# A change to a kernel

A Trainium2 kernel in raw Bass for eight cores. Each change is traced through the code before it is run; then its result is given, and at the end why.

## The inputs

From the reference program:

~~~python
D_MODEL = 1024
BATCH = 8
SEQ = 2048
DEPTH = 1
PLE_DIM = 256
POOL_WIDTH = D_MODEL // 2
POOL_GROUPS = 4
POOL_GROUP_DIM = POOL_WIDTH // POOL_GROUPS
POOL_WINDOWS = (2, 4, 8, 16)
SB_HEAD_DIM = 64
SB_HEADS = (D_MODEL // 2) // SB_HEAD_DIM
SB_WIDTH = SB_HEADS * SB_HEAD_DIM
Q_BLOCK = 128
N_BRANCHES = 2
OFF_Q = POOL_WIDTH
OFF_K = OFF_Q + SB_WIDTH
OFF_V = OFF_K + SB_WIDTH
OFF_GATE = OFF_V + SB_WIDTH
IN_WIDTH = OFF_GATE + N_BRANCHES * D_MODEL
N_GROUPS = 4
EXPERTS_PER_GROUP = 8
TOP_K_IN_GROUP = 2
D_EXPERT = D_MODEL // 2
LN_EPS = 1e-5
DEEPNORM_ALPHA = (2.0 * DEPTH) ** 0.25
DEEPNORM_BETA = (8.0 * DEPTH) ** -0.25
def setup_inputs(seed: int = 0) -> dict:
    key = jax.random.key(seed)
    ks = jax.random.split(key, 24)
    L, D = DEPTH, D_MODEL
    def nrm(k, shape, scale):
        return jax.random.normal(k, shape, jnp.float32) * scale
    col_scale = jnp.concatenate([
        jnp.ones((POOL_WIDTH + 2 * SB_WIDTH,), jnp.float32),
        jnp.full((SB_WIDTH,), DEEPNORM_BETA, jnp.float32),
        jnp.ones((N_BRANCHES * D,), jnp.float32)])
    return {
        "x": nrm(ks[0], (BATCH, SEQ, D), 1.0),
        "p": nrm(ks[1], (DEPTH, BATCH, SEQ, PLE_DIM), 1.0),
        "w_in": nrm(ks[2], (L, D, IN_WIDTH), D ** -0.5) * col_scale,
        "w_pool": nrm(ks[3], (L, POOL_GROUPS, POOL_GROUP_DIM, POOL_GROUP_DIM), POOL_GROUP_DIM ** -0.5),
        "pool_scale": 1.0 + nrm(ks[4], (L, POOL_WIDTH), 0.1),
        "w_pu": nrm(ks[5], (L, POOL_WIDTH, D), DEEPNORM_BETA * POOL_WIDTH ** -0.5),
        "w_au": nrm(ks[6], (L, SB_WIDTH, D), DEEPNORM_BETA * SB_WIDTH ** -0.5),
        "w_o": nrm(ks[7], (L, D, D), DEEPNORM_BETA * D ** -0.5),
        "ln1_g": 1.0 + nrm(ks[8], (L, D), 0.02),
        "ln1_b": nrm(ks[9], (L, D), 0.02),
        "w_rg": nrm(ks[10], (L, D, N_GROUPS), D ** -0.5),
        "b_rg": nrm(ks[11], (L, N_GROUPS), 0.01),
        "w_re": nrm(ks[12], (L, N_GROUPS, D, EXPERTS_PER_GROUP), D ** -0.5),
        "b_re": nrm(ks[13], (L, N_GROUPS, EXPERTS_PER_GROUP), 0.01),
        "w_eg": nrm(ks[14], (L, N_GROUPS, EXPERTS_PER_GROUP, D, D_EXPERT), DEEPNORM_BETA * D ** -0.5),
        "w_eu": nrm(ks[15], (L, N_GROUPS, EXPERTS_PER_GROUP, D, D_EXPERT), DEEPNORM_BETA * D ** -0.5),
        "w_ed": nrm(ks[16], (L, N_GROUPS, EXPERTS_PER_GROUP, D_EXPERT, D), DEEPNORM_BETA * D_EXPERT ** -0.5),
        "w_pg": nrm(ks[17], (L, D, D), D ** -0.5),
        "w_pp": nrm(ks[18], (L, PLE_DIM, D), DEEPNORM_BETA * PLE_DIM ** -0.5),
        "ln2_g": 1.0 + nrm(ks[19], (L, D), 0.02),
        "ln2_b": nrm(ks[20], (L, D), 0.02),
    }
~~~

## The kernel

This version passes the check below. Parts that the changes do not touch are left out, as marked.

~~~python
import numpy as np
from contextlib import ExitStack
import concourse.bass as bass
import concourse.mybir as mybir
from concourse.bass_utils import run_bass_kernel_spmd
F32 = mybir.dt.float32
BF16 = mybir.dt.bfloat16
AF = mybir.ActivationFunctionType
ALU = mybir.AluOpType
AX = mybir.AxisListType
S = 2048
D = 1024
NT = S // 128
ALPHA = 2.0 ** 0.25
EPS = 1e-5
# ... lines 16 to 27 stand in the diff
T_K = T_ONE + 32
T_E = T_K + 32
# ... lines 30 to 36 stand in the diff
        return nc.dram_tensor(name, list(shape), F32, kind="ExternalInput").ap()
    x_d = din("x", [S, D])
    pT_d = din("pT", [256, S])
    win_d = din("w_in", [D, 4096])
# ... lines 41 to 49 left out
    weg_d = din("w_eg", [NEXP * 128, 4096])
    weu_d = din("w_eu", [NEXP * 128, 4096])
    wed_d = din("w_ed", [NEXP * 128, 4096])
# ... lines 53 to 59 left out
    xs_dram = nc.dram_tensor("xsorted", [NROW, D], BF16).ap()
    ys_dram = nc.dram_tensor("ysorted", [NROW, D], F32).ap()
    acc_dram = nc.dram_tensor("accum", [S, D], F32).ap()
    out_d = nc.dram_tensor("out", [S, D], F32, kind="ExternalOutput").ap()
    with ExitStack() as es:
        arena = es.enter_context(nc.sbuf_tensor("arena", [128, ARENA_KB * 256], F32))
        ps = es.enter_context(nc.psum_tensor("ps", [128, 4096], F32))
        def sem(name):
            return es.enter_context(nc.semaphore(name))
        def R(kb, nkb, dt=F32):
            a = arena[:, int(kb * 256):int((kb + nkb) * 256)]
            return a if dt == F32 else a.bitcast(dt)
        def bank(b, n=1):
            return ps[:, b * 512:(b + n) * 512]
        def k3(ap, k):
            return ap.rearrange("p (k n) -> p k n", k=k)
        ident = R(0, 0.5)
# ... lines 77 to 81 left out
        g_bc = R(3, 4)
        b_bc = R(7, 4)
# ... lines 84 to 86 left out
        XT = k3(R(14, 32, BF16), 8)
# ... lines 88 to 90 left out
        QT = k3(R(78, 16, BF16), 4)
# ... lines 92 to 108 left out
        tabs = R(12.25, 0.75)[:, 0:NTAB]
        idbf = R(13, 0.25, BF16)
        zt = R(176, 2, BF16)
        MG = k3(R(78, 32, BF16), 8)
# ... lines 113 to 121 left out
        xr = [R(46, 4), R(50, 4)]
        rbufs = [R(54, 4), R(58, 4)]
# ... lines 124 to 131 stand in the diff
        sgb = [R(202, 2), R(204, 2)]
        RA, RB = R(46, 2), R(48, 2)
# ... lines 134 to 157 stand in the diff
        d_xs = [sem("d_xs0"), sem("d_xs1")]
# ... lines 159 to 200 left out
        s_y = sem("s_y")
# ... lines 202 to 215 left out
        s_pg = sem("s_pg")
        s_pp = sem("s_pp")
        s_sgb = sem("s_sgb")
        s_tb = sem("s_tb")
        s_acc = sem("s_acc")
# ... lines 221 to 225 left out
        s_idx = sem("s_idx")
        s_zt = sem("s_zt")
        d_z = sem("d_z")
        d_sc = sem("d_sc")
# ... lines 230 to 237 stand in the diff
        s_g = sem("s_g")
        s_u = sem("s_u")
        s_sg = sem("s_sg")
        s_h = sem("s_h")
        s_dn = sem("s_dn")
        s_ya = sem("s_ya")
# ... lines 244 to 261 stand in the diff
        for n in range(80):
# ... lines 263 to 275 left out
        UN = [(h, hf, kb) for h in range(8) for hf in range(2) for kb in range(8 * hf + 7, -1, -1)]
# ... lines 277 to 279 left out
        FIRST = [kb == 8 * hf + 7 for (h, hf, kb) in UN]
# ... lines 281 to 283 left out
        nFILL = [sum(FILL[:u]) for u in range(NU + 1)]
# ... lines 285 to 290 stand in the diff
            sp.dma_start(out=ident, in_=ident_d).then_inc(d_ident, 16)
            sp.dma_start(out=cstf, in_=cst_d).then_inc(d_cst, 16)
            sp.dma_start(out=pscale, in_=pscale_d).then_inc(d_misc, 16)
            sp.dma_start(out=g_bc, in_=ln1g_d.partition_broadcast(128)).then_inc(d_misc, 16)
            sp.dma_start(out=b_bc, in_=ln1b_d.partition_broadcast(128)).then_inc(d_misc, 16)
# ... lines 296 to 308 left out
            sp.wait_ge(s_wbf, 2)
# ... lines 310 to 323 stand in the diff
            for i in range(NT + 2):
# ... lines 325 to 328 left out
                if i >= 2:
                    t = i - 2
                    sp.wait_ge(s_acc, 2 * t + 2)
                    sp.dma_start(out=acc_dram[t * 128:(t + 1) * 128, :], in_=x1bs[t % 3]).then_inc(d_acc[t % 3], 16)
# ... lines 333 to 367 stand in the diff
            for i in range(NT):
# ... lines 369 to 373 left out
                for k in range(8):
                    ins = pe.transpose(out=ps[:, b * 1024 + k * 128: b * 1024 + (k + 1) * 128], in_=xs[b][:, k * 128:(k + 1) * 128], identity=ident)
                ins.then_inc(s_xtp, 1)
# ... lines 377 to 381 left out
            def proj(n, w, m, tc):
                free_bank(n)
                for k in range(8):
                    ins = pe.matmul(bank(n % 8), lhsT=w[:, k, m * 128:(m + 1) * 128], rhs=XT[:, k, tc * 512:(tc + 1) * 512], start=(k == 0), stop=(k == 7))
# ... lines 386 to 494 left out
            def heads(i):
# ... lines 496 to 504 left out
                for k in range(8):
                    ins = pe.matmul(ps[:, 2048:2084], lhsT=x1Tfs[b][:, k, :], rhs=wr_sb[:, k, :], start=(k == 0), stop=(k == 7))
                ins.then_inc(s_lg, 1)
                for hh in (1, 0):
                    if hh == 0:
                        pe.wait_ge(s_log, i + 1)
                    for k in range(8):
                        ins = pe.matmul(bank(4 + hh), lhsT=XTt[b][:, k, :], rhs=wpg_bf[:, k, hh * 512:(hh + 1) * 512], start=(k == 0), stop=(k == 7))
# ... lines 513 to 515 left out
                    for k in range(2):
                        ins = pe.matmul(bank(6 + hh), lhsT=pT[:, k, i * 128:(i + 1) * 128], rhs=wpp_bf[:, k, hh * 512:(hh + 1) * 512], start=(k == 0), stop=(k == 1))
                    ins.then_inc(s_pp, 1)
# ... lines 519 to 525 left out
            pe.wait_ge(s_mask, 1)
# ... lines 527 to 582 stand in the diff
                act.wait_ge(s_xtp, i + 1)
                act.copy(out=XT[:, 0:4, i * 128:(i + 1) * 128], in_=k3(bank(2 * (i % 2)), 4)).then_inc(s_xta, 1)
# ... lines 585 to 625 left out
            def weights(u):
# ... lines 627 to 631 left out
                act.activation(out=Ab[zb][:, c0:], in_=PBp[:, c0:], func=AF.Exp, scale=-1.0).then_inc(s_a, 1)
            for it in range(NU + 1):
                if it < NU:
# ... lines 635 to 641 stand in the diff
                if it >= 2:
# ... lines 643 to 645 left out
            for it in range(NT + 2):
                if 1 <= it <= NT:
                    i = it - 1
                    act.wait_ge(s_x1, i + 1)
                    act.copy(out=X1B[:, i, :], in_=x1bs[i % 3]).then_inc(s_xb, 1)
                if it < NT:
                    i = it
                    st = STT[:, i, :]
# ... lines 654 to 664 left out
                if 1 <= it <= NT:
                    i = it - 1
                    act.wait_ge(s_t1, i + 1)
                    if i >= 2:
                        act.wait_ge(s_pg, 2 * (i - 1))
                    act.copy(out=XTt[i % 2][:, 0:4, :], in_=k3(bank(2), 4)).then_inc(s_ta, 1)
                    act.wait_ge(s_td, 2 * i + 1)
                    act.copy(out=XTt[i % 2][:, 4:8, :], in_=k3(bank(3), 4)).then_inc(s_ta, 1)
            act.wait_ge(s_ex, 1)
# ... lines 674 to 711 stand in the diff
                dve.wait_ge(s_xtp, i + 1)
# ... lines 713 to 789 left out
            def scale_and_bias(st, i, rstd, nb):
                v, t, y, q = st[:, 4:5], st[:, 5:6], st[:, 6:7], st[:, 7:8]
                n = 9 * i
                def then(ins):
                    nonlocal n
                    n += 1
                    ins.then_inc(rstd, 1)
                    dve.wait_ge(rstd, n)
                then(dve.tensor_scalar(out=v, in0=st[:, 1:2], scalar1=EPS, scalar2=None, op0=ALU.add))
                then(dve.tensor_scalar(out=t.bitcast(I32), in0=v.bitcast(I32), scalar1=1, scalar2=None, op0=ALU.logical_shift_right))
                then(dve.tensor_scalar(out=y.bitcast(I32), in0=t.bitcast(I32), scalar1=-1.0, scalar2=float(0x5f3759df), op0=ALU.mult, op1=ALU.add))
                for c in (3.0, 12.0, 768.0):
                    then(dve.scalar_tensor_tensor(out=q, in0=y, scalar=y, in1=v, op0=ALU.mult, op1=ALU.mult))
                    then(dve.scalar_tensor_tensor(out=y, in0=q, scalar=c, in1=y, op0=ALU.subtract, op1=ALU.mult))
                dve.scalar_tensor_tensor(out=st[:, 3:4], in0=st[:, 0:1], scalar=2.0 ** -13, in1=y, op0=ALU.mult, op1=ALU.mult)
                dve.tensor_scalar(out=st[:, 2:3], in0=y, scalar1=-2.0 ** -13, scalar2=None, op0=ALU.mult).then_inc(nb, 1)
# ... lines 806 to 849 left out
            def chain(ins):
                ins.then_inc(s_q, 1)
                nq[0] += 1
                dve.wait_ge(s_q, nq[0])
# ... lines 854 to 906 left out
            ov, ovi, df = RS[:, 0:32], RS[:, 704:736], RS[:, 736:768]
# ... lines 908 to 910 left out
            cmp_ = RA[:, 0:32 * NTHR].rearrange("p (e j) -> p e j", j=NTHR)
            chain(dve.tensor_tensor(out=cmp_, in0=cnt.unsqueeze(2).to_broadcast([128, 32, NTHR]), in1=tabrow(12, NTHR, 32), op=ALU.is_gt))
# ... lines 913 to 921 stand in the diff
            chain(dve.tensor_tensor(out=four(RA), in0=four(RB), in1=gm4, op=ALU.mult))
            chain(dve.tensor_tensor(out=four(RD), in0=four(RA), in1=by_group(mk1), op=ALU.mult))
            chain(dve.reduce_sum(out=gm, in_=RD.rearrange("p (t e) -> p t e", t=T), axis=AX.X))
            chain(dve.tensor_tensor(out=four(RE_), in0=four(RA), in1=by_group(mk2), op=ALU.mult))
            chain(dve.reduce_sum(out=m1, in_=RE_.rearrange("p (t e) -> p t e", t=T), axis=AX.X))
            chain(dve.tensor_copy(out=idx1, in_=gm))
            chain(dve.tensor_copy(out=idx2, in_=m1))
            dve.tensor_copy(out=RS[:, 0:1], in_=RS[:, 0:1]).then_inc(s_idx, 1)
            half = (NOV + 1) // 2
            for a in range(0, NOV, half):
                n = min(half, NOV - a)
                c3 = RA[:, 0:n * 32].rearrange("p (j e) -> p j e", e=32)
# ... lines 934 to 989 stand in the diff
            pool.tensor_copy(out=cbf_flat, in_=cstf[:, 0:384]).then_inc(s_cbf, 1)
            pool.wait_ge(d_ident, 16)
            pool.tensor_copy(out=idbf, in_=ident).then_inc(s_cbf, 1)
# ... lines 993 to 1063 left out
            for it in range(len(GATES)):
                pair, cc, tc = GATES[it]
                tb = etmp[it % 2]
                pool.wait_ge(s_gm, 2 * it + 2)
                pool.tensor_tensor(out=MG[:, pair * 4 + cc, tc * 512:(tc + 1) * 512], in0=tb[2], in1=tb[3], op=ALU.add).then_inc(s_mg, 1)
# ... lines 1069 to 1092 stand in the diff
                pool.tensor_tensor(out=x1bs[i % 3], in0=x1bs[i % 3], in1=g_bc, op=ALU.mult).then_inc(s_x1g, 1)
# ... lines 1094 to 1136 stand in the diff
    triU = (j[:, None] >= j[None, :]).astype(np.float32)
    ones = np.ones((128, 128), np.float32)
    mask01 = (j[:, None] < j[None, :]).astype(np.float32)
    rcs = np.zeros((4, 16), np.float32)
# ... lines 1141 to 1143 left out
    return np.ascontiguousarray(np.concatenate([triU, ones, mask01, rcs], axis=1).astype(np.float32))
# ... lines 1145 to 1175 left out
~~~

## The check

Each version is built for the chip and then run in the instruction-level simulator with its race detector on. The run must end, and the outputs must be finite and agree with the reference within bounds. A version can fail by a data race, a semaphore race, a deadlock, NaN or inf, wrong values, a read of memory that it has not written, or a refusal by the build. The simulator fills memory that was never written with NaN and refuses most reads of bytes that still belong to an earlier tile. The race detector takes semaphore waits and drains, with what follows from them, as order. Queue order serves between TensorE's matmuls and transposes, except in the row-tile case below; on another engine it does not order a compute instruction's write after an earlier compute instruction's read, whatever the distance. It also counts as data races, when nothing orders them, two engines on one PSUM bank and 32-partition quadrant, reads included; two matmuls from different row tiles of one tiling mode into one bank and quadrant; and two Pool instructions in which different Q7 cores both read or both write the same 16 partitions, the cores being counted from each operand's start partition. A wait on an engine's compute instruction covers its earlier compute instructions. Most reads of SBUF or PSUM bytes last written under another tensor's name are refused, padding included.

## Change 1, to the kernel above

~~~diff
--- before.py
+++ after.py
@@ -16,12 +16,14 @@
 NEXP = 32
 WIN = (2, 4, 8, 16)
 ARENA_KB = 207
-CAP = 192
-HC = CAP // 2
-NOV = 2 * S // (CAP + 1)
-NTILE = NEXP + NOV
-NROW = NTILE * CAP
-NTHR = (S - CAP + CAP - 1) // CAP
+CB = 144
+HB = CB // 2
+CO = 128
+NTHR = -(-(S - CB) // CO)
+NOV = max(min(n * NTHR, (2 * S - n * (CB - CO + 1)) // CO) for n in range(1, NEXP + 1))
+NROW = NEXP * CB + NOV * CO
+NSEQ = NEXP + NOV
+assert NOV == NEXP - 1
 U32 = mybir.dt.uint32
 I32 = mybir.dt.int32
 T_ONE = 12 + NTHR
@@ -30,7 +32,9 @@
 T_J = T_E + 32
 T_P = T_J + NOV
 NTAB = T_P + 1
-NZ = NROW * D // 128 // 4096 + -(-(NROW * D // 128 % 4096) // 512)
+ZCOL = NROW * D // 128
+ZCUT = [(a, min(4096, ZCOL - a)) for a in range(0, ZCOL, 4096)]
+assert ZCOL % 1024 == 0
 def build():
     nc = bass.Bass("TRN2", target_bir_lowering=False)
     def din(name, shape):
@@ -124,8 +128,8 @@
         x1bs = [R(62 + 4 * j, 4) for j in range(3)]
         LOG = k3(R(74, 2.25), NT)
         wr_sb = k3(R(76.5, 1.125), 8)
-        tb2 = [R(134, 2), R(136, 2)]
-        bnst = [R(138, 0.0625)[:, 0:12], R(138.0625, 0.0625)[:, 0:12]]
+        tb2 = [R(186, 2), R(188, 2)]
+        bnst = [R(13.25, 0.0625)[:, 0:12], R(13.3125, 0.0625)[:, 0:12]]
         STT = k3(R(206, 0.5), NT)
         x1Tfs = [k3(R(190, 4), 8), k3(R(194, 4), 8)]
         XTt = [k3(R(198, 2, BF16), 8), k3(R(200, 2, BF16), 8)]
@@ -134,24 +138,29 @@
         MA, MB, MC = R(52, 1, BF16), R(53, 1, BF16), R(54, 1, BF16)
         RD, RE_ = R(55, 2), R(57, 2)
         RS = R(59, 3)
-        w1g, w2g = R(202, 0.0625), R(202.0625, 0.0625)
-        idx1, idx2 = R(202.125, 0.0625, U32), R(202.1875, 0.0625, U32)
-        widx = R(202.25, 0.25, U32)
-        wg_s = [k3(R(110 + 24 * j, 8, BF16), 8) for j in range(3)]
-        wu_s = [k3(R(118 + 24 * j, 8, BF16), 8) for j in range(3)]
-        wd_s = [k3(R(126 + 24 * j, 8, BF16), 4) for j in range(3)]
-        xt = [k3(R(62 + 4 * j, 4, BF16)[0:HC, :], 2) for j in range(3)]
-        XTs = [k3(R(190 + 3 * j, 3, BF16), 8) for j in range(2)]
-        hT = [k3(R(196 + 1.5 * j, 1.5, BF16), 4) for j in range(2)]
-        sgx = [R(199 + 1.5 * j, 1.5) for j in range(2)]
-        ysb = [k3(R(78 + 8 * j, 8)[0:HC, :], 2) for j in range(2)]
-        xtp = [ps[:, j * 512:(j + 1) * 512].bitcast(BF16)[:, 0:4 * CAP].rearrange("p (k n) -> p k n", k=4) for j in range(2)]
-        accb = [R(14 + 4 * j, 4) for j in range(3)]
-        ya = [R(26 + 4 * j, 4) for j in range(3)]
-        yb = [R(38, 4), R(42, 4), R(46, 4)]
-        ob = [R(50, 4), R(54, 4)]
-        bnst2 = [R(58, 0.0625)[:, 0:12], R(58.0625, 0.0625)[:, 0:12]]
-        STT2 = k3(R(59, 0.5), NT)
+        w1g, w2g = R(206.5, 0.0625), R(206.5625, 0.0625)
+        idx1, idx2 = R(206.625, 0.0625, U32), R(206.6875, 0.0625, U32)
+        widx, oidx = R(206.75, 0.125, U32), R(206.875, 0.125, U32)
+        def expert_slot(kb):
+            return k3(R(kb, 8, BF16), 8), k3(R(kb + 8, 8, BF16), 8), k3(R(kb + 16, 8, BF16), 4)
+        w_b = [expert_slot(110 + 24 * j) for j in range(3)]
+        w_o = [expert_slot(78), expert_slot(14)]
+        xt_b = [k3(R(46 + 4 * j, 4, BF16)[0:HB, :], 2) for j in range(3)]
+        xt_o = [R(58, 2, BF16), R(60, 2, BF16)]
+        XTs = [k3(R(62, 2.25, BF16), 8), k3(R(65, 2, BF16), 8)]
+        hT = [k3(R(68, 1.125, BF16), 4), k3(R(69.5, 1, BF16), 4)]
+        sgx = [[R(71 + 1.125 * d2, 1.125) for d2 in range(2)], [R(71 + 1.125 * d2, 1) for d2 in range(2)]]
+        y_b = [k3(R(182 + 8 * j, 8)[0:HB, :], 2) for j in range(2)]
+        y_o = [R(198 + 4 * j, 4) for j in range(2)]
+        dg = [[R((38 if i < 8 else 102) + i % 8 + 0.5 * q, 0.5) for q in range(2)] for i in range(NT)]
+        def xtp(rows):
+            return [ps[:, j * 512:(j + 1) * 512].bitcast(BF16)[:, 0:4 * rows].rearrange("p (k n) -> p k n", k=4) for j in range(2)]
+        accb = [R(158 + 4 * i, 4) if i < 6 else R(110 + 4 * (i - 6), 4) for i in range(NT)]
+        ya = [R(14 + 4 * j, 4) for j in range(6)]
+        yb = [R(78 + 4 * j, 4) for j in range(6)]
+        ob = [R(46 + 4 * j, 4) for j in range(4)]
+        bnst2 = [R(13.25, 0.0625)[:, 0:12], R(13.3125, 0.0625)[:, 0:12]]
+        STT2 = k3(R(62, 0.5), NT)
         d_ident = sem("d_ident")
         d_cst = sem("d_cst")
         d_misc = sem("d_misc")
@@ -230,8 +239,14 @@
         d_wg = [sem("d_wg%d" % j) for j in range(3)]
         d_wu = [sem("d_wu%d" % j) for j in range(3)]
         d_wd = [sem("d_wd%d" % j) for j in range(3)]
-        d_x = [sem("d_x%d" % j) for j in range(3)]
-        d_y = [sem("d_y0"), sem("d_y1")]
+        d_xb = [sem("d_xb%d" % j) for j in range(3)]
+        d_xo = [sem("d_xo%d" % j) for j in range(2)]
+        d_og = [sem("d_og%d" % j) for j in range(2)]
+        d_ou = [sem("d_ou%d" % j) for j in range(2)]
+        d_od = [sem("d_od%d" % j) for j in range(2)]
+        d_yb = [sem("d_yb%d" % j) for j in range(2)]
+        d_yo = [sem("d_yo%d" % j) for j in range(2)]
+        s_dg = sem("s_dg")
         s_tr = sem("s_tr")
         s_xta2 = sem("s_xta2")
         s_xtd2 = sem("s_xtd2")
@@ -244,18 +259,18 @@
         s_yd = sem("s_yd")
         d_ln2 = sem("d_ln2")
         d_al = [sem("d_al%d" % j) for j in range(3)]
-        d_ga = [sem("d_ga%d" % j) for j in range(3)]
-        d_gb = [sem("d_gb%d" % j) for j in range(3)]
-        n_a = sem("n_a")
-        n_u = sem("n_u")
+        d_ga = [sem("d_ga%d" % j) for j in range(6)]
+        d_gb = [sem("d_gb%d" % j) for j in range(6)]
+        n_sum = sem("n_sum")
         n_bn = sem("n_bn")
         n_mv = sem("n_mv")
+        n_sd = sem("n_sd")
         n_rstd = sem("n_rstd")
         n_nb = sem("n_nb")
         n_nrm = sem("n_nrm")
         n_g = sem("n_g")
         n_b = sem("n_b")
-        d_out = [sem("d_out0"), sem("d_out1")]
+        d_out = [sem("d_out%d" % j) for j in range(4)]
         block = es.enter_context(nc.Block())
         EV = []
         ca = cd = turn = 0
@@ -285,6 +300,14 @@
         nADD = [sum(kb > 0 for (h, hf, kb) in UN[:u]) for u in range(NU + 1)]
         def pieces(c0):
             return [(c0, 512), (512, 1024)] if c0 < 512 else [(c0, 1024)]
+        def base(s):
+            return s % 2 == 0
+        def rows_of(s):
+            return CB if base(s) else CO
+        def chunks_of(s):
+            return [(0, HB), (HB, CB)] if base(s) else [(0, CO)]
+        nY = [s // 2 * 3 + s % 2 * 2 for s in range(NSEQ + 1)]
+        nDN = [2 * n for n in nY]
         GATES = [(pair, cc, tc) for pair in range(2) for cc in range(4) for tc in range(4)]
         @block.sync
         def _(sp):
@@ -310,14 +333,8 @@
             win_block(wst[1], 3).then_inc(d_wst[1], 16)
             sp.wait_ge(s_zt, 1)
             zrows = xs_dram.rearrange("r d -> (r d)").rearrange("(p n) -> p n", p=128)
-            ncol = NROW * D // 128
-            for a in range(0, ncol, 4096):
-                w = min(4096, ncol - a) // 1024 if (min(4096, ncol - a) % 1024 == 0) else 0
-                if w:
-                    sp.dma_start(out=zrows[:, a:a + 1024 * w].rearrange("p (r n) -> p r n", r=w), in_=zt[:, 0:1024].unsqueeze(1).to_broadcast([128, w, 1024])).then_inc(d_z, 16)
-                else:
-                    for a2 in range(a, ncol, 512):
-                        sp.dma_start(out=zrows[:, a2:a2 + 512], in_=zt[:, 0:512]).then_inc(d_z, 16)
+            for (a, w) in ZCUT:
+                sp.dma_start(out=zrows[:, a:a + w].rearrange("p (r n) -> p r n", n=1024), in_=zt[:, 0:1024].unsqueeze(1).to_broadcast([128, w // 1024, 1024])).then_inc(d_z, 16)
             sp.dma_start(out=tabs, in_=tab_d).then_inc(d_tab, 16)
             sp.wait_ge(s_gp, len(GATES))
             sp.dma_start(out=wr_sb, in_=wr_d.rearrange("(k p) n -> p k n", p=128)).then_inc(d_wr, 16)
@@ -333,35 +350,31 @@
             sp.wait_ge(s_x1, NT)
             sp.dma_start(out=g_bc, in_=ln2g_d.partition_broadcast(128)).then_inc(d_ln2, 16)
             sp.dma_start(out=b_bc, in_=ln2b_d.partition_broadcast(128)).then_inc(d_ln2, 16)
-            def load_rows(j):
-                if j >= 3:
-                    sp.wait_ge(s_tr, j - 2)
-                sp.dma_start(out=xt[j % 3], in_=xs_dram[j * CAP:(j + 1) * CAP, :].rearrange("(p q) n -> p q n", q=2)).then_inc(d_x[j % 3], 16)
+            def load_rows(e):
+                sp.dma_start(out=xt_b[e % 3], in_=xs_dram[e * CB:(e + 1) * CB, :].rearrange("(p q) n -> p q n", q=2)).then_inc(d_xb[e % 3], 16)
+            sp.wait_ge(s_idx, 2)
             sp.wait_ge(d_sc, 16 * 2 * NT)
             for t in range(3):
                 sp.wait_ge(d_acc[t], 16 * ((NT - t + 2) // 3))
-            load_rows(0)
-            load_rows(1)
-            for i in range(3):
-                sp.dma_start(out=accb[i], in_=acc_dram[i * 128:(i + 1) * 128, :]).then_inc(d_al[i], 16)
-            for j in range(NTILE):
-                if j + 2 < NTILE:
-                    load_rows(j + 2)
-                sp.wait_ge(s_ya, 2 * j + 2)
-                sp.wait_ge(s_yd, 2 * j + 2)
-                sp.dma_start(out=ys_dram[j * CAP:(j + 1) * CAP, :].rearrange("(p q) n -> p q n", q=2), in_=ysb[j % 2]).then_inc(d_y[j % 2], 16)
+            for e in range(3):
+                load_rows(e)
+            for e in range(NEXP):
+                if e + 3 < NEXP:
+                    sp.wait_ge(s_tr, 2 * e + 1)
+                    load_rows(e + 3)
+                sp.wait_ge(s_ya, nY[2 * e + 1])
+                sp.wait_ge(s_yd, nY[2 * e + 1])
+                sp.dma_start(out=ys_dram[e * CB:(e + 1) * CB, :].rearrange("(p q) n -> p q n", q=2), in_=y_b[e % 2]).then_inc(d_yb[e % 2], 16)
+                if e >= NEXP - 3:
+                    g = e - (NEXP - 3)
+                    sp.wait_ge(s_dn, nDN[2 * e + 1])
+                    for i in range(6 * g, min(6 * g + 6, NT)):
+                        sp.dma_start(out=accb[i], in_=acc_dram[i * 128:(i + 1) * 128, :]).then_inc(d_al[g], 16)
             for i in range(NT):
-                if i >= 3:
-                    sp.wait_ge(n_a, i - 2)
-                    sp.dma_start(out=accb[i % 3], in_=acc_dram[i * 128:(i + 1) * 128, :]).then_inc(d_al[i % 3], 16)
-                if i >= 2:
-                    sp.wait_ge(n_b, i - 1)
-                    sp.dma_start(out=out_d[(i - 2) * 128:(i - 1) * 128, :], in_=ob[i % 2]).then_inc(d_out[i % 2], 16)
-            for i in range(NT - 2, NT):
                 sp.wait_ge(n_b, i + 1)
-                sp.dma_start(out=out_d[i * 128:(i + 1) * 128, :], in_=ob[i % 2]).then_inc(d_out[i % 2], 16)
-            sp.wait_ge(d_out[0], 16 * (NT // 2))
-            sp.wait_ge(d_out[1], 16 * (NT // 2))
+                sp.dma_start(out=out_d[i * 128:(i + 1) * 128, :], in_=ob[i % 4]).then_inc(d_out[i % 4], 16)
+            for j in range(4):
+                sp.wait_ge(d_out[j], 16 * (NT // 4))
         @block.tensor
         def _(pe):
             pe.wait_ge(d_ident, 16)
@@ -527,56 +540,89 @@
             pe.matmul(bank(0), lhsT=mask01, rhs=MA, start=True, stop=False)
             pe.matmul(bank(0)[:, 32:512], lhsT=ones_bf, rhs=MB[:, 0:480], start=False, stop=True)
             pe.matmul(bank(1)[:, 0:32], lhsT=ones_bf, rhs=MB[:, 480:512], start=True, stop=True).then_inc(s_rank, 1)
-            def rows_T(j):
-                pe.wait_ge(d_x[j % 3], 16 * (j // 3 + 1))
-                if j >= 1:
-                    pe.wait_ge(s_xta2, j)
-                    pe.wait_ge(s_xtd2, j)
+            def rows_T(s):
+                n = s // 2
+                if base(s):
+                    pe.wait_ge(d_xb[n % 3], 16 * (n // 3 + 1))
+                else:
+                    pe.wait_ge(d_xo[n % 2], 16 * (n // 2 + 1))
+                if s >= 1:
+                    pe.wait_ge(s_xta2, s)
+                    pe.wait_ge(s_xtd2, s)
+                tp = xtp(rows_of(s))
                 for k in range(8):
-                    for q in range(2):
-                        ins = pe.transpose(out=xtp[k // 4][:, k % 4, q * HC:(q + 1) * HC], in_=xt[j % 3][:, q, k * 128:(k + 1) * 128], identity=idbf[0:HC, 0:HC])
+                    for q, (a, b) in enumerate(chunks_of(s)):
+                        rows = xt_b[n % 3][:, q, :] if base(s) else xt_o[n % 2]
+                        ins = pe.transpose(out=tp[k // 4][:, k % 4, a:b], in_=rows[:, k * 128:(k + 1) * 128], identity=idbf[0:b - a, 0:b - a])
                 ins.then_inc(s_tr, 1)
-            def gate_up(j):
-                b, s3 = j % 2, j % 3
-                pe.wait_ge(s_xta2, j + 1)
-                pe.wait_ge(s_xtd2, j + 1)
+            def gate_up(s):
+                n, rows = s // 2, rows_of(s)
+                pe.wait_ge(s_xta2, s + 1)
+                pe.wait_ge(s_xtd2, s + 1)
+                wg, wu, wd = w_b[n % 3] if base(s) else w_o[n % 2]
                 for d2 in range(2):
-                    n = 2 * j + d2
-                    pe.wait_ge(d_wg[s3], 16 * (j // 3 + 1))
-                    if n >= 2:
-                        pe.wait_ge(s_sg, n - 1)
+                    if base(s):
+                        pe.wait_ge(d_wg[n % 3], 16 * (n // 3 + 1))
+                    else:
+                        pe.wait_ge(d_og[n % 2], 16 * (n // 2 + 1))
+                    if s >= 1:
+                        pe.wait_ge(s_sg, 2 * s + d2 - 1)
                     for c in range(2):
                         for k in range(8):
-                            ins = pe.matmul(bank(2 + d2)[:, c * CAP:(c + 1) * CAP], lhsT=wg_s[s3][:, k, (2 * d2 + c) * 128:(2 * d2 + c + 1) * 128], rhs=XTs[b][:, k, :], start=(k == 0), stop=(k == 7))
+                            ins = pe.matmul(bank(2 + d2)[:, c * rows:(c + 1) * rows], lhsT=wg[:, k, (2 * d2 + c) * 128:(2 * d2 + c + 1) * 128], rhs=XTs[s % 2][:, k, :], start=(k == 0), stop=(k == 7))
                     ins.then_inc(s_g, 1)
-                    pe.wait_ge(d_wu[s3], 16 * (j // 3 + 1))
-                    if n >= 2:
-                        pe.wait_ge(s_h, n - 1)
+                    if base(s):
+                        pe.wait_ge(d_wu[n % 3], 16 * (n // 3 + 1))
+                    else:
+                        pe.wait_ge(d_ou[n % 2], 16 * (n // 2 + 1))
+                    if s >= 1:
+                        pe.wait_ge(s_h, 2 * s + d2 - 1)
                     for c in range(2):
                         for k in range(8):
-                            ins = pe.matmul(bank(4 + d2)[:, c * CAP:(c + 1) * CAP], lhsT=wu_s[s3][:, k, (2 * d2 + c) * 128:(2 * d2 + c + 1) * 128], rhs=XTs[b][:, k, :], start=(k == 0), stop=(k == 7))
+                            ins = pe.matmul(bank(4 + d2)[:, c * rows:(c + 1) * rows], lhsT=wu[:, k, (2 * d2 + c) * 128:(2 * d2 + c + 1) * 128], rhs=XTs[s % 2][:, k, :], start=(k == 0), stop=(k == 7))
                     ins.then_inc(s_u, 1)
-            def down(j):
-                b, s3 = j % 2, j % 3
-                pe.wait_ge(s_h, 2 * j + 2)
-                pe.wait_ge(d_wd[s3], 16 * (j // 3 + 1))
-                for m in range(2):
-                    n = 2 * j + m
+            def down(s):
+                n = s // 2
+                pe.wait_ge(s_h, 2 * s + 2)
+                if base(s):
+                    pe.wait_ge(d_wd[n % 3], 16 * (n // 3 + 1))
+                else:
+                    pe.wait_ge(d_od[n % 2], 16 * (n // 2 + 1))
+                wd = (w_b[n % 3] if base(s) else w_o[n % 2])[2]
+                for m, (a, b) in enumerate(chunks_of(s)):
                     for hh in range(2):
-                        if n >= 1:
-                            pe.wait_ge(s_yd if hh else s_ya, n)
+                        if nY[s] + m:
+                            pe.wait_ge(s_yd if hh else s_ya, nY[s] + m)
                         for dc in range(4):
-                            ins = pe.matmul(bank(6 + hh)[0:HC, :], lhsT=hT[b][:, dc, m * HC:(m + 1) * HC], rhs=wd_s[s3][:, dc, hh * 512:(hh + 1) * 512], start=(dc == 0), stop=(dc == 3))
+                            ins = pe.matmul(bank(6 + hh)[0:b - a, :], lhsT=hT[s % 2][:, dc, a:b], rhs=wd[:, dc, hh * 512:(hh + 1) * 512], start=(dc == 0), stop=(dc == 3))
                         ins.then_inc(s_dn, 1)
             pe.wait_ge(s_idx, 1)
             rows_T(0)
-            for j in range(NTILE + 1):
-                if j + 1 < NTILE:
-                    rows_T(j + 1)
-                if j < NTILE:
-                    gate_up(j)
-                if j >= 1:
-                    down(j - 1)
+            for s in range(NSEQ + 1):
+                if s + 1 < NSEQ:
+                    rows_T(s + 1)
+                if s < NSEQ:
+                    gate_up(s)
+                if s >= 1:
+                    down(s - 1)
+            pe.wait_ge(s_dg, 2 * NT)
+            for i in range(NT):
+                b = i % 6
+                pe.wait_ge(d_al[i // 6], 16 * min(6, NT - i // 6 * 6))
+                if i == 0:
+                    pe.wait_ge(s_ya, nY[NSEQ])
+                    pe.wait_ge(s_yd, nY[NSEQ])
+                if i >= 4:
+                    pe.wait_ge(n_nrm, i - 3)
+                pe.wait_ge(d_ga[b], 16 * (i // 6 + 1))
+                pe.wait_ge(d_gb[b], 16 * (i // 6 + 1))
+                for hh in range(2):
+                    to = bank(i % 4 * 2 + hh)
+                    half = slice(hh * 512, (hh + 1) * 512)
+                    pe.matmul(to, lhsT=ident, rhs=accb[i][:, half], start=True, stop=False)
+                    pe.matmul(to, lhsT=dg[i][0], rhs=ya[b][:, half], start=False, stop=False)
+                    ins = pe.matmul(to, lhsT=dg[i][1], rhs=yb[b][:, half], start=False, stop=True)
+                ins.then_inc(n_sum, 1)
         @block.scalar
         def _(act):
             for i in range(NT):
@@ -635,7 +681,7 @@
                     soft(it)
                 if it >= 1:
                     weights(it - 1)
-            act.wait_ge(d_z, 16 * NZ)
+            act.wait_ge(d_z, 16 * len(ZCUT))
             for it in range(len(GATES)):
                 pb = (it % 2) * 4
                 act.wait_ge(s_gp, it + 1)
@@ -674,38 +720,44 @@
             act.activation(out=RS[:, 64:128], in_=RS[:, 64:128], func=AF.Exp).then_inc(s_exa, 1)
             act.wait_ge(s_ex, 2)
             act.activation(out=RS[:, 32:48], in_=RS[:, 32:48], func=AF.Exp).then_inc(s_exa, 1)
-            def rows_a(j):
-                act.wait_ge(s_tr, j + 1)
-                if j >= 2:
-                    act.wait_ge(s_u, 2 * (j - 1))
-                act.copy(out=XTs[j % 2][:, 0:4, :], in_=xtp[0]).then_inc(s_xta2, 1)
-            def silu(j):
+            def rows_a(s):
+                act.wait_ge(s_tr, s + 1)
+                if s >= 2:
+                    act.wait_ge(s_u, 2 * (s - 1))
+                act.copy(out=XTs[s % 2][:, 0:4, :], in_=xtp(rows_of(s))[0]).then_inc(s_xta2, 1)
+            def silu(s):
                 for d2 in range(2):
-                    n = 2 * j + d2
-                    act.wait_ge(s_g, n + 1)
-                    if n >= 2:
-                        act.wait_ge(s_h, n - 1)
-                    act.activation(out=sgx[d2], in_=bank(2 + d2)[:, 0:2 * CAP], func=AF.Silu).then_inc(s_sg, 1)
-            def out_a(j):
-                if j >= 2:
-                    act.wait_ge(d_y[j % 2], 16 * (j // 2))
-                for m in range(2):
-                    act.wait_ge(s_dn, 4 * j + 2 * m + 1)
-                    act.copy(out=ysb[j % 2][:, m, 0:512], in_=bank(6)[0:HC, :]).then_inc(s_ya, 1)
+                    act.wait_ge(s_g, 2 * s + d2 + 1)
+                    if s >= 2:
+                        act.wait_ge(s_h, 2 * s + d2 - 3)
+                    act.activation(out=sgx[s % 2][d2], in_=bank(2 + d2)[:, 0:2 * rows_of(s)], func=AF.Silu).then_inc(s_sg, 1)
+            def out_a(s):
+                n = s // 2
+                if n >= 2:
+                    act.wait_ge((d_yb if base(s) else d_yo)[n % 2], 16 * (n // 2))
+                for m, (a, b) in enumerate(chunks_of(s)):
+                    act.wait_ge(s_dn, nDN[s] + 2 * m + 1)
+                    act.copy(out=y_b[n % 2][:, m, 0:512] if base(s) else y_o[n % 2][:, 0:512], in_=bank(6)[0:b - a, :]).then_inc(s_ya, 1)
             rows_a(0)
-            for j in range(NTILE + 1):
-                if j + 1 < NTILE:
-                    rows_a(j + 1)
-                if j < NTILE:
-                    silu(j)
-                if j >= 1:
-                    out_a(j - 1)
-            for i in range(NT):
-                st = STT2[:, i, :]
-                act.wait_ge(n_nb, i + 1)
-                if i >= 2:
-                    act.wait_ge(d_out[i % 2], 16 * (i // 2))
-                act.activation(out=ob[i % 2], in_=yb[i % 3], func=AF.Identity, scale=st[:, 2:3], bias=st[:, 3:4]).then_inc(n_nrm, 1)
+            for s in range(NSEQ + 1):
+                if s + 1 < NSEQ:
+                    rows_a(s + 1)
+                if s < NSEQ:
+                    silu(s)
+                if s >= 1:
+                    out_a(s - 1)
+            for it in range(NT + 1):
+                if it < NT:
+                    st = STT2[:, it, :]
+                    act.wait_ge(n_mv, it + 1)
+                    act.activation(out=st[:, 4:5], in_=st[:, 1:2], func=AF.Sqrt, bias=EPS).then_inc(n_sd, 1)
+                if it >= 1:
+                    i = it - 1
+                    st = STT2[:, i, :]
+                    act.wait_ge(n_nb, i + 1)
+                    if i >= 4:
+                        act.wait_ge(d_out[i % 4], 16 * (i // 4))
+                    act.activation(out=ob[i % 4], in_=ps[:, i % 4 * 1024:i % 4 * 1024 + 1024], func=AF.Identity, scale=st[:, 2:3], bias=st[:, 3:4]).then_inc(n_nrm, 1)
         @block.vector
         def _(dve):
             for i in range(NT):
@@ -913,9 +965,9 @@
             chain(dve.reduce_sum(out=ov, in_=cmp_, axis=AX.X))
             chain(dve.tensor_tensor_scan(out=ovi, data0=tabs[:, T_ONE:T_ONE + 32], data1=ov, initial=0.0, op0=ALU.mult, op1=ALU.add))
             chain(dve.tensor_tensor(out=df, in0=ovi, in1=ov, op=ALU.subtract))
-            chain(dve.scalar_tensor_tensor(out=df, in0=df, scalar=float(CAP), in1=tabs[:, T_K:T_K + 32], op0=ALU.mult, op1=ALU.add))
+            chain(dve.scalar_tensor_tensor(out=df, in0=df, scalar=float(CO), in1=tabs[:, T_K:T_K + 32], op0=ALU.mult, op1=ALU.add))
             rk = bank(0)
-            chain(dve.scalar_tensor_tensor(out=RB.rearrange("p (t e) -> p t e", t=T), in0=rk.rearrange("p (t e) -> p t e", t=T), scalar=float(CAP),
+            chain(dve.scalar_tensor_tensor(out=RB.rearrange("p (t e) -> p t e", t=T), in0=rk.rearrange("p (t e) -> p t e", t=T), scalar=float(CB),
                                            in1=df.unsqueeze(1).to_broadcast([128, T, 32]), op0=ALU.is_ge, op1=ALU.mult))
             chain(dve.tensor_tensor(out=RB, in0=RB, in1=rk, op=ALU.add))
             chain(dve.tensor_tensor(out=RB.rearrange("p (t e) -> p t e", t=T), in0=RB.rearrange("p (t e) -> p t e", t=T), in1=tabrow(T_E, 32), op=ALU.add))
@@ -934,56 +986,59 @@
                 chain(dve.tensor_tensor(out=c3, in0=ovi.unsqueeze(1).to_broadcast([128, n, 32]), in1=tabs[:, T_J + a:T_J + a + n].unsqueeze(2).to_broadcast([128, n, 32]), op=ALU.is_le))
                 chain(dve.reduce_sum(out=RB[:, a:a + n], in_=c3, axis=AX.X))
             chain(dve.tensor_scalar(out=RB[:, 0:NOV], in0=RB[:, 0:NOV], scalar1=128.0, scalar2=tabs[:, T_P:T_P + 1], op0=ALU.mult, op1=ALU.add))
-            dve.tensor_copy(out=widx[:, 0:NOV], in_=RB[:, 0:NOV]).then_inc(s_idx, 1)
-            def rows_d(j):
-                dve.wait_ge(s_tr, j + 1)
-                if j >= 2:
-                    dve.wait_ge(s_u, 2 * (j - 1))
-                dve.tensor_copy(out=XTs[j % 2][:, 4:8, :], in_=xtp[1]).then_inc(s_xtd2, 1)
-            def act_mul(j):
-                if j >= 2:
-                    dve.wait_ge(s_dn, 4 * (j - 1))
+            chain(dve.tensor_copy(out=widx[:, 0:NOV], in_=RB[:, 0:NOV]))
+            tj = tabs[:, T_J:T_J + NOV]
+            chain(dve.tensor_scalar(out=RB[:, 0:NOV], in0=tj, scalar1=ovi[:, 31:32], scalar2=float(2 * NROW), op0=ALU.is_ge, op1=ALU.mult))
+            chain(dve.scalar_tensor_tensor(out=RB[:, 0:NOV], in0=tj, scalar=float(CO), in1=RB[:, 0:NOV], op0=ALU.mult, op1=ALU.add))
+            dve.tensor_scalar(out=oidx[:, 0:NOV], in0=RB[:, 0:NOV], scalar1=tabs[:, T_P:T_P + 1], scalar2=float(NEXP * CB), op0=ALU.add, op1=ALU.add).then_inc(s_idx, 1)
+            def rows_d(s):
+                dve.wait_ge(s_tr, s + 1)
+                if s >= 2:
+                    dve.wait_ge(s_u, 2 * (s - 1))
+                dve.tensor_copy(out=XTs[s % 2][:, 4:8, :], in_=xtp(rows_of(s))[1]).then_inc(s_xtd2, 1)
+            def act_mul(s):
+                if s >= 2:
+                    dve.wait_ge(s_dn, nDN[s - 1])
                 for d2 in range(2):
-                    n = 2 * j + d2
-                    dve.wait_ge(s_u, n + 1)
-                    dve.wait_ge(s_sg, n + 1)
-                    dve.tensor_tensor(out=hT[j % 2][:, 2 * d2:2 * d2 + 2, :], in0=k3(bank(4 + d2)[:, 0:2 * CAP], 2), in1=k3(sgx[d2], 2), op=ALU.mult).then_inc(s_h, 1)
-            def out_d2(j):
-                if j >= 2:
-                    dve.wait_ge(d_y[j % 2], 16 * (j // 2))
-                for m in range(2):
-                    dve.wait_ge(s_dn, 4 * j + 2 * m + 2)
-                    dve.tensor_copy(out=ysb[j % 2][:, m, 512:1024], in_=bank(7)[0:HC, :]).then_inc(s_yd, 1)
+                    dve.wait_ge(s_u, 2 * s + d2 + 1)
+                    dve.wait_ge(s_sg, 2 * s + d2 + 1)
+                    dve.tensor_tensor(out=hT[s % 2][:, 2 * d2:2 * d2 + 2, :], in0=k3(bank(4 + d2)[:, 0:2 * rows_of(s)], 2), in1=k3(sgx[s % 2][d2], 2), op=ALU.mult).then_inc(s_h, 1)
+            def out_d2(s):
+                n = s // 2
+                if n >= 2:
+                    dve.wait_ge((d_yb if base(s) else d_yo)[n % 2], 16 * (n // 2))
+                for m, (a, b) in enumerate(chunks_of(s)):
+                    dve.wait_ge(s_dn, nDN[s] + 2 * m + 2)
+                    dve.tensor_copy(out=y_b[n % 2][:, m, 512:1024] if base(s) else y_o[n % 2][:, 512:1024], in_=bank(7)[0:b - a, :]).then_inc(s_yd, 1)
             rows_d(0)
-            for j in range(NTILE + 1):
-                if j + 1 < NTILE:
-                    rows_d(j + 1)
-                if j < NTILE:
-                    act_mul(j)
-                if j >= 1:
-                    out_d2(j - 1)
+            for s in range(NSEQ + 1):
+                if s + 1 < NSEQ:
+                    rows_d(s + 1)
+                if s < NSEQ:
+                    act_mul(s)
+                if s >= 1:
+                    out_d2(s - 1)
             dve.wait_ge(d_ln2, 32)
-            for i in range(NT):
-                b = i % 3
-                st = STT2[:, i, :]
-                dve.wait_ge(d_al[b], 16 * (i // 3 + 1))
-                dve.wait_ge(d_ga[b], 16 * (i // 3 + 1))
-                dve.scalar_tensor_tensor(out=ya[b], in0=ya[b], scalar=w1g[:, i:i + 1], in1=accb[b], op0=ALU.mult, op1=ALU.add).then_inc(n_a, 1)
-                dve.wait_ge(n_a, i + 1)
-                dve.wait_ge(d_gb[b], 16 * (i // 3 + 1))
-                dve.scalar_tensor_tensor(out=yb[b], in0=yb[b], scalar=w2g[:, i:i + 1], in1=ya[b], op0=ALU.mult, op1=ALU.add).then_inc(n_u, 1)
-                dve.wait_ge(n_u, i + 1)
-                dve.bn_stats(out=bnst2[i % 2][:, 0:6], in_=yb[b][:, 0:512]).then_inc(n_bn, 1)
-                dve.bn_stats(out=bnst2[i % 2][:, 6:12], in_=yb[b][:, 512:1024]).then_inc(n_bn, 1)
-                dve.wait_ge(n_bn, 2 * i + 2)
-                dve.bn_aggr(out=st[:, 0:2], in_=bnst2[i % 2]).then_inc(n_mv, 1)
-                dve.wait_ge(n_mv, i + 1)
-                scale_and_bias(st, i, n_rstd, n_nb)
-                if i >= 1:
-                    dve.wait_ge(n_nrm, i)
-                    dve.tensor_tensor(out=ob[(i - 1) % 2], in0=ob[(i - 1) % 2], in1=g_bc, op=ALU.mult).then_inc(n_g, 1)
-            dve.wait_ge(n_nrm, NT)
-            dve.tensor_tensor(out=ob[(NT - 1) % 2], in0=ob[(NT - 1) % 2], in1=g_bc, op=ALU.mult).then_inc(n_g, 1)
+            for it in range(NT + 2):
+                if it < NT:
+                    st, bn = STT2[:, it, :], bnst2[it % 2]
+                    dve.wait_ge(n_sum, it + 1)
+                    dve.bn_stats(out=bn[:, 0:6], in_=bank(it % 4 * 2)).then_inc(n_bn, 1)
+                    dve.bn_stats(out=bn[:, 6:12], in_=bank(it % 4 * 2 + 1)).then_inc(n_bn, 1)
+                    dve.wait_ge(n_bn, 2 * it + 2)
+                    dve.bn_aggr(out=st[:, 0:2], in_=bn).then_inc(n_mv, 1)
+                if 1 <= it <= NT:
+                    st = STT2[:, it - 1, :]
+                    dve.wait_ge(n_sd, it)
+                    dve.reciprocal(out=st[:, 2:3], in_=st[:, 4:5]).then_inc(n_rstd, 1)
+                    dve.wait_ge(n_rstd, it)
+                    dve.scalar_tensor_tensor(out=st[:, 3:4], in0=st[:, 0:1], scalar=-1.0, in1=st[:, 2:3], op0=ALU.mult, op1=ALU.mult).then_inc(n_nb, 1)
+                if it >= 2:
+                    o = ob[(it - 2) % 4]
+                    dve.wait_ge(n_nrm, it - 1)
+                    dve.tensor_tensor(out=o, in0=o, in1=g_bc, op=ALU.mult).then_inc(n_g, 1)
+                    dve.wait_ge(n_g, it - 1)
+                    dve.tensor_tensor(out=o, in0=o, in1=b_bc, op=ALU.add).then_inc(n_b, 1)
         @block.gpsimd
         def _(pool):
             pool.wait_ge(d_cst, 16)
@@ -1069,24 +1124,22 @@
             pool.wait_ge(s_mg, len(GATES))
             pool.dma_start(out=pT, in_=pT_d.rearrange("(k p) n -> p k n", p=128)).then_inc(d_wpp, 16)
             pool.dma_start(out=wpp_bf, in_=wpp_d.rearrange("(k p) n -> p k n", p=128)).then_inc(d_wpp, 16)
-            last = pool.to_reg(NEXP * 128 - 1)
-            def load_expert(j):
-                s3 = j % 3
-                if j >= 3:
-                    pool.wait_ge(s_u, 2 * (j - 2))
-                if j < NEXP:
-                    rows = slice(j * 128, (j + 1) * 128)
-                    pool.dma_start(out=wg_s[s3].rearrange("p k n -> p (k n)"), in_=weg_d[rows, :]).then_inc(d_wg[s3], 16)
-                    pool.dma_start(out=wu_s[s3].rearrange("p k n -> p (k n)"), in_=weu_d[rows, :]).then_inc(d_wu[s3], 16)
-                    if j >= 3:
-                        pool.wait_ge(s_dn, 4 * (j - 2))
-                    pool.dma_start(out=wd_s[s3].rearrange("p k n -> p (k n)"), in_=wed_d[rows, :]).then_inc(d_wd[s3], 16)
-                else:
-                    off = bass.IndirectOffsetOnAxis(ap=widx[:, j - NEXP:j - NEXP + 1], axis=0)
-                    pool.indirect_dma_start(out=wg_s[s3].rearrange("p k n -> p (k n)"), out_offset=None, in_=weg_d, in_offset=off, bounds_check=last, oob_is_err=False).then_inc(d_wg[s3], 16)
-                    pool.indirect_dma_start(out=wu_s[s3].rearrange("p k n -> p (k n)"), out_offset=None, in_=weu_d, in_offset=off, bounds_check=last, oob_is_err=False).then_inc(d_wu[s3], 16)
-                    pool.wait_ge(s_dn, 4 * (j - 2))
-                    pool.indirect_dma_start(out=wd_s[s3].rearrange("p k n -> p (k n)"), out_offset=None, in_=wed_d, in_offset=off, bounds_check=last, oob_is_err=False).then_inc(d_wd[s3], 16)
+            last_w = pool.to_reg(NEXP * 128 - 1)
+            last_r = pool.to_reg(NROW - 1)
+            def flat(w):
+                return w.rearrange("p k n -> p (k n)")
+            def load_gate(e):
+                pool.dma_start(out=flat(w_b[e % 3][0]), in_=weg_d[e * 128:(e + 1) * 128, :]).then_inc(d_wg[e % 3], 16)
+            def load_up(e):
+                pool.dma_start(out=flat(w_b[e % 3][1]), in_=weu_d[e * 128:(e + 1) * 128, :]).then_inc(d_wu[e % 3], 16)
+            def load_down(e):
+                pool.dma_start(out=flat(w_b[e % 3][2]), in_=wed_d[e * 128:(e + 1) * 128, :]).then_inc(d_wd[e % 3], 16)
+            def fetch(o, m, w_d, arrived):
+                pool.indirect_dma_start(out=flat(w_o[o % 2][m]), out_offset=None, in_=w_d, in_offset=bass.IndirectOffsetOnAxis(ap=widx[:, o:o + 1], axis=0),
+                                        bounds_check=last_w, oob_is_err=False).then_inc(arrived[o % 2], 16)
+            def fetch_rows(o):
+                pool.indirect_dma_start(out=xt_o[o % 2], out_offset=None, in_=xs_dram, in_offset=bass.IndirectOffsetOnAxis(ap=oidx[:, o:o + 1], axis=0),
+                                        bounds_check=last_r, oob_is_err=False).then_inc(d_xo[o % 2], 16)
             pool.wait_ge(d_misc, 64)
             for i in range(NT):
                 pool.wait_ge(s_nrm, i + 1)
@@ -1094,43 +1147,70 @@
                 pool.wait_ge(s_x1g, i + 1)
                 pool.tensor_tensor(out=x1bs[i % 3], in0=x1bs[i % 3], in1=b_bc, op=ALU.add).then_inc(s_x1, 1)
                 if i == 0:
-                    load_expert(0)
-            pool.wait_ge(s_tb, 2 * NT)
-            pool.wait_ge(s_acc, 2 * NT)
-            load_expert(1)
-            load_expert(2)
+                    load_gate(0)
+                    load_up(0)
+                    load_down(0)
+                    load_gate(1)
+            pool.wait_ge(s_y, NT)
+            load_up(1)
+            load_down(1)
+            pool.wait_ge(s_pg, 2 * NT)
+            pool.wait_ge(s_pp, 2 * NT)
+            load_gate(2)
+            load_up(2)
+            load_down(2)
             pool.wait_ge(s_xb, NT)
             pool.wait_ge(s_idx, 1)
             for i in range(NT):
                 for idx in (idx1, idx2):
                     pool.indirect_dma_start(out=xs_dram, out_offset=bass.IndirectOffsetOnAxis(ap=idx[:, i:i + 1], axis=0), in_=X1B[:, i, :], in_offset=None).then_inc(d_sc, 16)
             pool.wait_ge(s_idx, 2)
-            for j in range(3, NTILE):
-                load_expert(j)
-            def gather(i):
-                b = i % 3
-                if i >= 3:
-                    pool.wait_ge(n_u, i - 2)
-                    pool.wait_ge(n_nrm, i - 2)
+            fetch(0, 0, weg_d, d_og)
+            fetch(0, 1, weu_d, d_ou)
+            fetch(0, 2, wed_d, d_od)
+            pool.wait_ge(d_sc, 16 * 2 * NT)
+            fetch_rows(0)
+            fetch_rows(1)
+            fetch(1, 0, weg_d, d_og)
+            fetch(1, 1, weu_d, d_ou)
+            fetch(1, 2, wed_d, d_od)
+            for i in range(NT):
+                for q, w in enumerate((w1g, w2g)):
+                    pool.tensor_scalar(out=dg[i][q], in0=ident, scalar1=w[:, i:i + 1], scalar2=None, op0=ALU.mult).then_inc(s_dg, 1)
+            for s in range(NSEQ):
+                n = s // 2
+                pool.wait_ge(s_u, 2 * s + 2)
+                if base(s):
+                    if n + 3 < NEXP:
+                        load_gate(n + 3)
+                        load_up(n + 3)
+                        pool.wait_ge(s_dn, nDN[s + 1])
+                        load_down(n + 3)
+                else:
+                    if n + 2 < NOV:
+                        fetch_rows(n + 2)
+                        fetch(n + 2, 0, weg_d, d_og)
+                        fetch(n + 2, 1, weu_d, d_ou)
+                        pool.wait_ge(s_dn, nDN[s + 1])
+                        fetch(n + 2, 2, wed_d, d_od)
+                    pool.wait_ge(s_ya, nY[s + 1])
+                    pool.wait_ge(s_yd, nY[s + 1])
+                    pool.indirect_dma_start(out=ys_dram, out_offset=bass.IndirectOffsetOnAxis(ap=oidx[:, n:n + 1], axis=0), in_=y_o[n % 2], in_offset=None,
+                                            bounds_check=last_r, oob_is_err=False).then_inc(d_yo[n % 2], 16)
+            for j in range(2):
+                pool.wait_ge(d_yb[j], 16 * ((NEXP - j + 1) // 2))
+                pool.wait_ge(d_yo[j], 16 * ((NOV - j + 1) // 2))
+            for i in range(NT):
+                b = i % 6
+                if i >= 6:
+                    pool.wait_ge(n_sum, i - 5)
                 pool.indirect_dma_start(out=ya[b], out_offset=None, in_=ys_dram, in_offset=bass.IndirectOffsetOnAxis(ap=idx1[:, i:i + 1], axis=0)).then_inc(d_ga[b], 16)
                 pool.indirect_dma_start(out=yb[b], out_offset=None, in_=ys_dram, in_offset=bass.IndirectOffsetOnAxis(ap=idx2[:, i:i + 1], axis=0)).then_inc(d_gb[b], 16)
-            pool.wait_ge(d_y[0], 16 * ((NTILE + 1) // 2))
-            pool.wait_ge(d_y[1], 16 * (NTILE // 2))
-            gather(0)
-            gather(1)
-            for i in range(NT):
-                if i + 2 < NT:
-                    gather(i + 2)
-                if i >= 1:
-                    pool.wait_ge(n_g, i)
-                    pool.tensor_tensor(out=ob[(i - 1) % 2], in0=ob[(i - 1) % 2], in1=b_bc, op=ALU.add).then_inc(n_b, 1)
-            pool.wait_ge(n_g, NT)
-            pool.tensor_tensor(out=ob[(NT - 1) % 2], in0=ob[(NT - 1) % 2], in1=b_bc, op=ALU.add).then_inc(n_b, 1)
     return nc
 def make_tables():
     e = np.arange(32)
-    row = np.concatenate([np.arange(4, 0, -1), np.arange(8, 0, -1), CAP + CAP * np.arange(NTHR), np.ones(32),
-                          (NEXP - 1) * CAP - CAP * e, CAP * e, np.arange(NOV)]).astype(np.float32)
+    row = np.concatenate([np.arange(4, 0, -1), np.arange(8, 0, -1), CB + CO * np.arange(NTHR), np.ones(32),
+                          (NEXP - 1) * CB - CB * e, CB * e, np.arange(NOV)]).astype(np.float32)
     return np.concatenate([np.broadcast_to(row, (128, row.size)), np.arange(128, dtype=np.float32)[:, None]], axis=1).astype(np.float32)
 def make_consts():
     j = np.arange(128)
~~~

### Trace

1. Hunks in order.
 - Constants: CAP 192 splits into CB=144 base rows and CO=128 overflow rows; NTHR, NOV, NROW, ZCUT follow.
 - Layout: tb2, bnst, idx1/idx2, widx and oidx move; w_b, w_o, xt_b, xt_o, XTs, hT, sgx, y_b, y_o, dg, accb, ya, yb, ob are placed anew.
 - Semaphores: d_xb, d_xo, d_og, d_ou, d_od, d_yb, d_yo, s_dg, n_sum, n_sd; d_out becomes four.
 - Helpers base, rows_of, chunks_of, nY, nDN.
 - SP: zeroing, row loads, accb loads, output stores.
 - PE: rows_T, gate_up and down over 63 alternating tiles; the final sum goes onto PSUM banks.
 - ACT: rows_a, silu, out_a; Sqrt; the normalisation reads PSUM.
 - DVE: routing constants, oidx, act_mul, out_d2, final norm.
 - Pool: expert loads, overflow gathers and scatters, dg.

2. Constants. NTHR = ceil(1904/128) = 15. For n=2 the bound is min(30, 31) = 30; for n=3 it is min(45, 4045//128 = 31) = 31, so NOV = 31 and the assert holds. NROW = 4608 + 3968 = 8576. ZCOL = 68608 = 67·1024; ZCUT has 17 pieces, the last 3072 wide. NTAB = 155 fits the 192 columns of `tabs`. `RA[:, 0:32 * NTHR]` takes 480 of 512 columns. These close.

3. Row formula. An overflow token gets df + rank + CB·e = (ovi−ov)·128 + 31·144 + rank, which is 4608 + (ovi−ov)·128 + (rank−144). A base token gets 144·e + rank. oidx is 4608 + 128·j + p, with 2·NROW added once j reaches `ovi[:, 31:32]`, so unused tiles exceed `last_r` and are skipped both at fetch and at scatter. The stale rows they compute on never reach ys_dram. The formula holds.

4. Slot moves. xt_b at 46–58 and xt_o at 58–62 lie on RA…RS. SP waits `s_idx, 2` before load_rows and Pool waits the same before fetch_rows, and the second increment sits on the last DVE routing instruction. XTs, hT and sgx at 62–73.25 lie on x1bs; the loads wait on every d_acc first. LOG starts at 74, clear of 73.25.

5. hT and XTs. act_mul(s) waits `s_dn, nDN[s - 1]`, which is down(s−2), the last reader of hT[s % 2]. rows_a(s) waits s_u ≥ 2(s−1), which is gate_up(s−2) complete. Both parities have their own addresses (62 and 65; 68 and 69.5), so depth two is enough.

6. sgx. The line is `sgx = [[R(71 + 1.125 * d2, 1.125) for d2 in range(2)], [R(71 + 1.125 * d2, 1) for d2 in range(2)]]`. For parity 0 the buffers start at 71 and 72.125; for parity 1 they also start at 71 and 72.125. The parities share bytes; only the length differs. The wait in silu is `act.wait_ge(s_h, 2 * s + d2 - 3)` for s ≥ 2. Since act_mul(s, d2) makes s_h equal 2s+d2+1, that value names act_mul(s−2, d2). Does anything else order act_mul(s−1, d2), which reads the same bytes, before silu(s, d2)? The needed count is 2s+d2−1.

7. First trip, s=1, d2=0: silu has no s_h wait and waits s_g ≥ 3. Its victim is act_mul(0,0), reading 71–72.125, count s_h = 1. On PE, gate(1,0) follows gate_up(0), which takes no s_h wait at s=0, and rows_T(2), which waits s_xta2 ≥ 2 and s_xtd2 ≥ 2. DVE issues rows_d(1) before act_mul(0), so s_xtd2 = 2 says nothing of it. The gate itself waits `s_sg, 2 * s + d2 - 1` = 1, an ACT event. ACT's rows_a(2) waits s_tr ≥ 3 and s_u ≥ 2, PE events. The wait `s_h, 1` stands in front of up(1,0), which comes after gate(1,0) has incremented s_g. Nothing orders the two accesses.

8. Middle trip, s=10, d2=0: needed s_h ≥ 19. silu waits 17. down(8) on PE, before gate_up(10), waits s_h ≥ 18; out_a(8) inherits the same. gate(10,0) waits s_sg ≥ 19. Eighteen covers act_mul(8) only. For d2=1, needed 20: gate(10,1) follows up(10,0), which waited for 19. By `s_h` alone both are one short, but down(8)'s second chunk also waits s_yd ≥ 13, which is out_d2(8), issued on DVE after act_mul(9), so this trip is ordered. Last trip s=62 has the same offsets, 123 needed and 122 by `s_h`, and the same kind of s_yd wait in down(60). At s=1 (step 7) the bytes are therefore written by ScalarE while VectorE may still read them. The Trainium skill's architecture page says engines run in parallel and meet only through semaphores, so PE's progress does not stand in for DVE's.

9. PSUM in the same loop: gate_up for bank 2+d2 waits silu(s−1, d2), and for bank 4+d2 waits act_mul(s−1, d2). These are exact; the relaxed count belongs only to sgx, as though it were double.

10. Tail buffers. accb 0–5 occupy 158–182, the w_b[2] slot, after expert 29 (29 % 3 = 2); accb 6–11 occupy 110–134 after expert 30 (slot 0); accb 12–15 occupy 134–150 after expert 31 (slot 1). SP waits nDN for each. dg at 38–46 and 102–110 stands outside w_o (14–38, 78–102). ya and yb reuse w_o after all d_yb and d_yo, which follow the last down. ob at 46–62 is written after n_nb, hence after the expert phase.

11. Final norm. PE waits `n_nrm, i - 3` before rewriting banks, and ACT reads a bank pair only after n_nb, past both bn_stats. Sqrt uses an immediate bias EPS; the Trainium skill's ScalarE page allows an immediate bias, though how the builder supplies that constant is not printed. Pool's waits for s_u, s_dn and s_ya name earlier tiles than its pending loads feed, so no cycle appears.

12. Weighing: the sgx overlap is met at s=1, on every schedule as far as ordering goes; the immediate bias is only a small build risk. The forecast is a data race between ScalarE's Silu write and VectorE's multiply read at 71 KiB.

Verdict before the run: it fails with a data race (chance of passing: 4 in 100).

### Result

The version failed with a data race.

~~~text
RaceCondition: Single-core race (core 0)
WRITE(arena) without proper synchronization with prior op READ(arena) which is DVE instruction #761, but this WRITE is only synchronized with DVE instructions through #760.
Prior Instruction I-17792 : DVE TensorTensor out=[dt.bfloat16@arena_set+34816:[[105984, 128], [1, 288]]] in=[dt.float32@ps_set+2048:[[4096, 128], [1, 288]], dt.float32@arena_set+18176:[[52992, 128], [1, 288]]] op=AluOpType.mult  update:S[s_h]++1
Current Instruction I-14880 : ACT Activation out=[dt.float32@arena_set+18176:[[52992, 128], [1, 256]]] in=[dt.float32@ps_set+1024:[[4096, 128], [1, 256]], 0, 1, 0] func=ActivationFunctionType.Silu  update:S[s_sg]++1
~~~

## Trying a fix

Step 7 found it: column 18176 is 71 KiB, where `sgx` of both parities starts. The prior VectorE #761, 288 wide, is act_mul(0,0); the current ScalarE write, 256 wide, is silu(1,0), ordered only through #760. Parity 1 needs its own bytes; the waits already allow depth two.

~~~diff
--- before.py
+++ after.py
@@ -150,5 +150,5 @@
         XTs = [k3(R(62, 2.25, BF16), 8), k3(R(65, 2, BF16), 8)]
         hT = [k3(R(68, 1.125, BF16), 4), k3(R(69.5, 1, BF16), 4)]
-        sgx = [[R(71 + 1.125 * d2, 1.125) for d2 in range(2)], [R(71 + 1.125 * d2, 1) for d2 in range(2)]]
+        sgx = [[R(71 + 1.125 * d2, 1.125) for d2 in range(2)], [R(74 + d2, 1) for d2 in range(2)]]
         y_b = [k3(R(182 + 8 * j, 8)[0:HB, :], 2) for j in range(2)]
         y_o = [R(198 + 4 * j, 4) for j in range(2)]
~~~

Parity 1 moves to 74–76, clear of parity 0's end at 73.25. Then `2 * s + d2 - 3` counts exactly the last reader of each buffer, and s=1 needs no count. The bytes belonged to LOG, likely last read before the first `s_idx` increment, which PE awaits before any gate matmul. A left-out late reader, or overlapping DRAM accesses between SP's stores and Pool's scatters on ys_dram, hidden until now, remain the risks; a pass is likelier than not. Chance of passing: 75 in 100.

The patched version passed the check.

The pass confirms that, with separate bytes per parity, the printed waits suffice for `sgx`; the patched version was not run on a chip. This cures the fault and keeps the change's two-tile depth, giving up 2 KiB at 74–76. That `LOG` was dead there was a guess at left-out lines, which the passing check supports. Waiting in `silu` for `2 * s + d2 - 1` from s = 1 should also mend it, at the cost of that depth.

## Why change 1 failed

The deciding rule is from the Trainium skill's architecture page: engines run in parallel, and unsynchronised access to one memory is a real hazard. A reused buffer's next write therefore has to be ordered after its latest reader on each other engine. The kernel before change 1 also had one buffer per d2, but waited `s_h, n - 1` with n = 2j+d2, exactly that reader. A chip could feed the multiply wrong values (not run).

The trace in hindsight. The forecast was right. Step 6 decided it by finding the shared addresses and the needed count, and step 7 by proving the pair unordered at s = 1. Step 8's `s_h` counts, recounted, hold. Step 11's open doubt, the immediate `bias=EPS`, is settled for the build and the simulator: the failing version reached the simulator, and the patched version passed with that line unchanged.

To carry over. When a change relaxes a semaphore count as if a buffer had become double, compute both buffers' byte ranges; if they overlap, either give them separate bytes or see that some wait orders the write after the immediately preceding tile's reader.
